# A change to a kernel

A Trainium2 kernel in raw Bass. Each change is traced through the code before it is run; then its result is given, and at the end why.

## The inputs

From the reference program:

~~~python
D_MODEL = 1024
BATCH = 1
SEQ = 1024
DEPTH = 1
DEC_BATCH = 8
DEC_SEQ = 4
PAST_LEN = 256
PAGE_SIZE = 128
HEAD_DIM = 64
W_FOX = D_MODEL // 4
W_NSA = D_MODEL // 4
W_HG = D_MODEL // 2
H_FOX = W_FOX // HEAD_DIM
H_NSA = W_NSA // HEAD_DIM
DK_HG = 128
DV_HG = 128
H_HG = W_HG // DV_HG
N_NSA_BRANCH_KV = 6
P_IN = 3 * W_FOX + H_FOX + W_NSA + N_NSA_BRANCH_KV * HEAD_DIM + 3 * H_NSA + 2 * H_HG * DK_HG + 2 * W_HG
Q_BLOCK = 128
FOX_FGATE_BIAS = 4.0
CMP_LEN = 32
CMP_STRIDE = 16
CMP_HIDDEN = 128
SLC_LEN = 64
SLC_TOPN = 16
N_LOCAL_FORCED = 2
WINDOW = 512
N_BUCKETS = 32
MAX_DIST = 128
HG_CHUNK = 64
N_EXPERTS = 16
N_GROUPS = 4
E_PER_GROUP = N_EXPERTS // N_GROUPS
TOPK = 2
D_EXPERT = 256
ALPHA = (2 * DEPTH) ** 0.25
BETA = (8 * DEPTH) ** -0.25
EPS = 1e-5
NEG = -1e30
BIG = 1e30
TINY = 1e-30
F32 = jnp.float32
kernel_name = 'hybrid_fox_nsa_hgrn2_grouped_moe_step'
~~~

The reference program's inputs, by name, type and shape:

~~~text
x_prompt: float32 [1, 1024, 1024]
x_sample: float32 [8, 4, 1024]
cache_fox_kv: float32 [1, 20, 128, 2, 4, 64]
cache_fox_logf: float32 [1, 20, 128, 4]
cache_nsa_kv: float32 [1, 20, 128, 4, 64]
state_nsa_win: float32 [1, 8, 256, 2, 64]
state_hgrn: float32 [1, 8, 4, 128, 128]
page_table: int32 [8, 2]
ln_in_g: float32 [1024]
ln_in_b: float32 [1024]
w_in: float32 [1, 1024, 3472]
b_in: float32 [1, 3472]
hg_lb_logits: float32 [1, 512]
hg_norm_g: float32 [1, 128]
nsa_cmp_w1: float32 [1, 2, 32, 64, 128]
nsa_cmp_w2: float32 [1, 2, 128, 64]
nsa_cmp_pe: float32 [1, 2, 32, 64]
rel_bias_table: float32 [32, 4]
w_out: float32 [1, 1024, 1024]
ln1_g: float32 [1, 1024]
ln1_b: float32 [1, 1024]
router_w: float32 [1024, 16]
router_bias: float32 [16]
exp_w1: float32 [1, 16, 1024, 256]
exp_w3: float32 [1, 16, 1024, 256]
exp_w2: float32 [1, 16, 256, 1024]
ln2_g: float32 [1, 1024]
ln2_b: float32 [1, 1024]
~~~

## The kernel

This version passes the check below. Parts that the changes do not touch are left out, as marked.

~~~python
import math
from contextlib import ExitStack
import numpy as np
import concourse.bass as bass
from concourse import mybir
F32 = mybir.dt.float32
I32 = mybir.dt.int32
ALU = mybir.AluOpType
ACT = mybir.ActivationFunctionType
AXX = mybir.AxisListType.X
P = 128
D = 1024
NC = D // P
# ... lines 14 to 22 left out
NE, FE = 16, 256
HR = 64
HALVES = NE + (2 * NTOK - NE) // HR
SEG = HALVES // 4
TILES = HALVES // 2
SLOTS = HALVES * HR
NLIM = -(-NTOK // HR)
assert HALVES == 4 * SEG
# ... lines 31 to 56 left out
def shape_constants():
    parts, at = [], 0
# ... lines 59 to 66 left out
    put("ident", np.eye(P))
# ... lines 68 to 95 left out
    put("limits", np.tile(np.where(np.arange(NLIM) > 0, np.arange(NLIM) * float(HR), -1.0), (P, 1)))
# ... lines 97 to 104 left out
    for n, m_ in enumerate(LEVELS):
# ... lines 106 to 121 left out
        self.sems, self.count, self.at = {}, {}, {}
# ... lines 123 to 133 left out
class Engine:
# ... lines 135 to 138 left out
    def at(self, event):
        key, n = self.ev.known[event] if self.ev.known else ("counting", 1)
        return self.ev.sem(key), n
# ... lines 142 to 144 left out
        self.last = self.key
# ... lines 146 to 148 left out
    def free(self, ring):
        n, depth = self.jobs.get(ring, -1) + 1, len(self.banks[ring])
        return self.at(("drained", ring, n - depth) if n >= depth else "ident_in")
    def emptied(self, ring):
        return self.at(("drained", ring, self.jobs[ring]))
    def bank(self, ring):
        n = self.jobs[ring] = self.jobs.get(ring, -1) + 1
        return self.banks[ring][n % len(self.banks[ring])]
# ... lines 157 to 168 left out
def program(nc, ctx, I, O_, known):
    ev = Events(nc, ctx, known)
    arena = ctx.enter_context(nc.sbuf_tensor("arena", [P, 53200], F32))
    banks = {r: [ctx.enter_context(nc.psum_tensor(f"{r}{n}", [P, 512], F32))[:, :] for n in range(4)] for r in ("vec", "act")}
    banks["turned"], banks["summed"] = banks["act"][0:3], banks["act"][3:4]
# ... lines 174 to 194 left out
    C = {n: consts[:, a:a + w] for n, (a, w) in CONST.items()}
    ident, ones = C["ident"], C["ones"]
# ... lines 197 to 211 left out
    tail = 53200 - 2 * 4096 - NC * NTOK
    z = Zone(tail)
    xT = z.take(NC * NTOK, NC)
    W = [z.take(4096, NC) for _ in range(2)]
    W_nkvg = Zone(z.at - 8192).take(NC * 400, NC)
# ... lines 217 to 229 left out
    lncol = zs.take(2 * NC, 2)
# ... lines 231 to 247 left out
    S = [[z.take(1024) for _ in range(2)] for _ in range(2)]
# ... lines 249 to 256 left out
    Wo = [Zone(attention_end + n * 4096).take(4096, NC) for n in (1, 0)]
    QN0 = Zone(attention_end).take(4 * SEQ, 4)
    assert attention_end + 4096 <= top
    zr = Zone(attention_end + NC * D)
    KC, VC, KCs, VCs, LFc = zr.take(64), zr.take(64), zr.take(120), zr.take(DB * 64, DB), zr.take(DB * NP * H, DB, NP)
    z = Zone(body + 4 * NTOK)
    X = z.take(NT * D, NT)
# ... lines 264 to 274 left out
    x1T = z.take(NC * NTOK, NC)
    Wgu = Zone(z.at - 4096).take(4 * NC * 512, 4, NC)
    z.take(3 * NC * 512)
    Wd = Zone(body - 4 * NTOK).take(4 * 2 * D, 4, 2)
    rbias, rw = zr.take(NE), zr.take(NC * 32, NC)
# ... lines 280 to 294 left out
    in_row, in_tile = zi.take(2 * NT * HR, 2 * NT), zi.take(2 * NT * HALVES, 2 * NT)
    zi.take(8 * TILES)
    rcmp = zi.take(HALVES * NE, HALVES)
    hid, hT = [zx.take(FE) for _ in range(2)], [zx.take(2 * P, 2) for _ in range(2)]
    eb = [zx.take(FE) for _ in range(2)]
    xg = [X[:, n, :].rearrange("p (c n) -> p c n", c=NC) for n in range(4)]
# ... lines 301 to 311 left out
    assert zx.at <= attention_end + NC * D
    zy = Zone(body + 4 * NTOK + NT * D)
    xgT = [zy.take(D, NC) for _ in range(2)]
# ... lines 315 to 323 left out
        return p[:n], p[n:n + 1], p[n + 1:]
    w_view = I["w_in"][0].rearrange("(c p) n -> p c n", p=P)
    PAIRS = [(h, i, kinds) for h in range(H) for i in range(8) for kinds in (("fox", "slc"), ("win", "cmp"))]
    def unit_keys(kind, i):
        if kind == "cmp":
            return 0, min(8 * i + 7, NCMP), 1
        first = max(0, i - 4) if kind == "win" else 0
        return first * P, (i + 1 - first) * P, i + 1 - first
    def local_blocks(i):
        blocks = range(max(0, i - 4), i + 1)
        return [[b for b in blocks if b % 2 == odd] for odd in range(2)]
    def score_chunks(i, kinds):
        if kinds[0] == "win":
            even, odd = (len(b) * P for b in local_blocks(i))
            return [(0, a, n) for a, n in ((0, even), (even, odd)) if n] + [(1, 0, unit_keys("cmp", i)[1])] * (len(kinds) - 1)
        return [(j, a, min(512, unit_keys(kind, i)[1] - a)) for a in (0, 512) for j, kind in enumerate(kinds) if a < unit_keys(kind, i)[1]]
    def bias_pieces(h, i, kind, a, n):
        first, L, _ = unit_keys(kind, i)
        if kind == "fox":
            off = min(n, i * P - a)
            whole = [(0, off, cumf[h % 2][:, a:a + off])] if off > 0 else []
            return whole + ([(n - P, P, foxdiag[h % 2][:, i, :])] if a + n == L else [])
        if kind == "cmp":
            return [(0, n, skew(strip_s[h % 2], 896 - P * i + 31, [16, n]))]
        if kind == "win":
            blocks = local_blocks(i)[a > 0]
            return [(0, n, skew(strip_w[h % 2], WIN - P * i + blocks[0] * P, [2 * P, len(blocks)], [1, P]))]
        return [(0, n, strip_s[h % 2][:, 896 - P * i + a:896 - P * i + a + n])]
    def least(i, kind, j):
        return 3 + 4 * j + sum(len(bias_pieces(0, i, kind, a, n)) for k, a, n in score_chunks(i, (kind,)))
    def score_tiles(d):
# ... lines 355 to 361 stand in the diff
            ("x0_loaded", "x1_loaded", "gu0_a_loaded", "gu1_a_loaded", "gu2_a_loaded", "gu3_a_loaded", "gu0_b_loaded", "gu1_b_loaded", "gu2_b_loaded", "gu3_b_loaded", "gu_half", "d0_loaded", "d1_loaded", "d2_loaded", "d3_loaded", "xt_filled", "xt_by_act", "xt_by_vec", "gu_filled", "exp_done",
             "silu_steps", "hidden_done", "ht_filled", "ht_done", "dn_filled", "y_left", "y_right", "y0_stored", "y1_stored")}
    x1_rows = nc.dram_tensor("x1_rows", (NTOK, D), F32, kind="Internal").ap()
    y_rows = nc.dram_tensor("y_rows", (SLOTS, D), F32, kind="Internal").ap()
    block = ctx.enter_context(nc.Block())
    def bcast(src, n):
        return bass.AP(src.tensor, src.offset, [[0, P], [1, n]])
    def after(k, n):
        return not isinstance(k, int) or k >= n
    def at_position(stream, j):
        return bass.ds(j + stream * SEG, 1)
    def load_gate_up(e, stream, expert, part, **only):
        slot, one, rows_of = (stream + 1) % 4, bass.ds(expert, 1), slice(part * D // 2, (part + 1) * D // 2)
        chunks = slice(part * NC // 2, (part + 1) * NC // 2)
        for dst, src in ((Wgu[:, slot, chunks, 0:FE], I["exp_w1"]), (Wgu[:, slot, chunks, FE:], I["exp_w3"])):
            e.dma_start(dst, src[0, one, rows_of].rearrange("e (c p) f -> p (e c) f", p=P), **only).then_inc(msem[f"gu{stream}_{'ab'[part]}_loaded"], 16)
    def load_down(e, stream, expert, **only):
        slot, one = (stream + 1) % 4, bass.ds(expert, 1)
        e.dma_start(Wd[:, slot], I["exp_w2"][0, one].rearrange("e (c p) f -> p (e c) f", p=P), **only).then_inc(msem[f"d{stream}_loaded"], 16)
    @block.sync
    def _(e):
        E = Engine(ev, e, "sync")
        xp, xs = I["x_prompt"][0], I["x_sample"].rearrange("b t d -> (b t) d")
        e.dma_start(onehot[0:33, :], I["bucket_rows"]).then_inc(*E.moved("bucket_in"))
        for t in range(NT):
            e.dma_start(X1[:rows(t), t, :], xp[t * P:(t + 1) * P] if t < 8 else xs).then_inc(*E.moved(f"x{t}_in"))
            if t == 2:
                e.dma_start(ident, I["consts"][:, 0:P]).then_inc(*E.moved("ident_in"))
                for n, name in enumerate(("ln_in_g", "ln_in_b")):
                    e.dma_start(lncol[:, n, :], I[name].rearrange("(c p) -> p c", p=P), allow_slow_non_contiguous=True).then_inc(*E.moved("lncol_in"))
        b = I["b_in"][0]
# ... lines 393 to 457 left out
        e.wait_ge(*E.at("VC ready"))
# ... lines 459 to 466 left out
        def load_wo(half, chunks):
            cols, name = slice(half * 512, half * 512 + 512), f"wo{half}_in"
            if chunks.start < 4:
                e.dma_start(Wo[half][0:64, chunks, :], wo_rows[0][:, chunks, cols]).then_inc(*E.moved(name))
                e.dma_start(Wo[half][64:128, chunks, :], wo_rows[1][:, chunks, cols]).then_inc(*E.moved(name))
            else:
                e.dma_start(Wo[half][:, chunks, :], wo_rows[2][:, chunks.start - 4:chunks.stop - 4, cols]).then_inc(*E.moved(name))
        load_wo(0, slice(0, 4))
        load_wo(0, slice(4, 8))
# ... lines 476 to 479 left out
        for h in range(2, H):
# ... lines 481 to 484 left out
            load_wo(1, slice(2 * h - 4, 2 * h - 2))
        for h in range(2, H):
            e.wait_ge(*E.at(("queries read", h)))
            load_wo(1, slice(2 * h, 2 * h + 2))
# ... lines 489 to 521 left out
        def next_gate_up(j, p):
            first, second = ((stream, expert_at(stream, j), fresh_at(stream, j)) for stream in (p, 2 + p))
            for part, read in enumerate(("gu_half", "gu_filled")):
# ... lines 525 to 535 left out
        with e.Fori(2, SEG) as j:
# ... lines 537 to 540 left out
        next_down(SEG - 1, 1)
# ... lines 542 to 547 left out
    def _(e):
        E = Engine(ev, e, "tensor")
        E.banks = banks
# ... lines 551 to 558 left out
        e.wait_ge(*E.at("ident_in"))
        def turn_normal(g):
            for t in GROUPS[g]:
                e.wait_ge(*E.at(("x normal", t)))
            for c in range(NC):
# ... lines 564 to 566 left out
                for n, t in enumerate(GROUPS[g]):
                    r = rows(t)
                    last = e.transpose(bk[:, n * P:n * P + r], X1[:r, t, c * P:(c + 1) * P], ident[:r, :r])
                last.then_inc(*E.filled(ring, ("x transposed pe", g)))
        def project(k, m, third):
# ... lines 572 to 575 left out
            for c in range(NC):
                last = mm(bk[:, 0:n], W[k % 2][:, c, m * P:(m + 1) * P], xT[:, c, a:a + n], start=c == 0, stop=c == NC - 1)
            last.then_inc(*E.filled("act", ("w_in used", k)))
        def project_values(h):
            for tiles in (range(0, 4), range(4, 8), range(8, 9)):
                e.wait_ge(*E.free("vec"))
                bk = E.bank("vec")
                for t in tiles:
                    r, o = rows(t), t % 4 * P
                    for c in range(NC):
                        last = mm(bk[:r, o:o + P], xT[:, c, t * P:t * P + r], W[h % 2][:, c, 3 * P:4 * P], start=c == 0, stop=c == NC - 1)
                last.then_inc(*E.filled("vec", ("w_in used", h)))
        def sample_tile(w, width, k):
# ... lines 589 to 591 left out
            for c in range(NC):
                for g in range(4):
                    last = mm(bk[NS * g:NS * g + NS, 0:n], xT[:, c, SEQ:], w[:, c, g * n:(g + 1) * n], start=c == 0, stop=c == NC - 1)
            last.then_inc(*E.filled("vec", ("w_in used", k)))
        def token_tile(t, w, width, k):
# ... lines 597 to 601 left out
            for c in range(NC):
                last = mm(bk[:r, 0:width], xT[:, c, t * P:t * P + r], w[:, c, 0:width], start=c == 0, stop=c == NC - 1)
# ... lines 604 to 606 left out
        for n, piece in enumerate(pieces_of(0)):
            if n < 3:
                e.wait_ge(*E.at(("xT ready", n)))
# ... lines 610 to 616 left out
        for h in range(H):
# ... lines 618 to 621 left out
            for l in range(8):
                for x in [("level q", h, l), ("level k", h, l)] if l < 7 else [("k", h), ("projected", h, 0)]:
                    e.wait_ge(*E.at(x))
                for g in range(2):
                    e.wait_ge(*E.free("vec"))
                    bk = E.bank("vec")
                    for c in range(4):
                        ch = slice((4 * g + c) * P, (4 * g + c + 1) * P)
# ... lines 630 to 639 left out
            for g in range(2):
                e.wait_ge(*E.free("act"))
                bk = E.bank("act")
                for c in range(4):
                    last = e.transpose(bk[:, c * P:(c + 1) * P], ke[:, (4 * g + c) * P:(4 * g + c + 1) * P], ident)
# ... lines 645 to 647 left out
            e.transpose(bk[:NS, 0:P], ke[:, SEQ:], ident).then_inc(*E.filled("act"))
            e.wait_ge(*E.at(("KeT", h)))
            e.wait_ge(*E.at(("V ready", h)))
# ... lines 651 to 689 left out
        def turn_keys(t):
# ... lines 691 to 693 left out
            for h in range(H):
                last = e.transpose(bk[0:64, h * P:(h + 1) * P], fkv[:, t, h * HD:(h + 1) * HD], ident)
            last.then_inc(*E.filled("act"))
        def turn_sparse_keys(t):
# ... lines 698 to 700 left out
            for n, a in enumerate((0, 64, 256 if t % 2 else 192)):
                last = e.transpose(bk[:, n * P:(n + 1) * P], nkvg[:, t, a:a + P], ident)
            last.then_inc(*E.filled("vec"))
        def turn_cached_keys(b):
            e.wait_ge(*E.free("act"))
            bk = E.bank("act")
            for n in range(4):
                last = e.transpose(bk[:, n * P:(n + 1) * P], KVT[:, b + n // NP, n % NP, :], ident)
# ... lines 709 to 716 left out
        for t in range(NT):
            token_tile(t, W_nkvg, 400, 6)
            if t == 0:
# ... lines 720 to 722 left out
                e.transpose(bk[:, 0:32], pe_sb[0:32, :], ident[0:32, 0:32]).then_inc(*E.filled("vec"))
# ... lines 724 to 740 left out
        def compressed_keys():
            e.wait_ge(*E.at(("cmp hidden", 0)))
# ... lines 743 to 745 left out
        def compressed_values():
            e.wait_ge(*E.at(("cmp hidden", 1)))
# ... lines 748 to 764 left out
        def scores(d):
            h, i, kinds = PAIRS[d]
            for j, a, n in score_chunks(i, kinds):
# ... lines 768 to 770 left out
                s = slice(0, 64) if kind == "fox" or odd else slice(64, 128)
# ... lines 772 to 780 left out
        def transposes(d):
            h, i, kinds = PAIRS[d]
            e.wait_ge(*E.at(("probs", d)))
            for j, kind in enumerate(kinds):
                _, L, nb = unit_keys(kind, i)
                for a in range(0, nb, 4):
                    e.wait_ge(*E.free("turned"))
                    bk = E.bank("turned")
                    for c in range(min(4, nb - a)):
                        n = min(P, L)
                        last = e.transpose(bk[:n, c * P:(c + 1) * P], score_tiles(d)[j][:, (a + c) * P:(a + c) * P + n], ident)
                    last.then_inc(*E.filled("turned", ("probs turned", d)))
        def values(d):
# ... lines 794 to 804 left out
            else:
                bk = E.banks["summed"][0]
# ... lines 807 to 819 left out
        e.wait_ge(*E.at("LF ready"))
        decay_rows(0)
        E.stage("attn")
        e.wait_ge(*E.at("QT ready"))
        e.wait_ge(*E.at("queries copied"))
# ... lines 825 to 827 left out
        for d in range(n + 3):
            if d == 1:
# ... lines 830 to 833 left out
                e.wait_ge(*E.at("KC ready"))
            if d == 2:
                e.wait_ge(*E.emptied("act"))
            if d == 4:
                e.wait_ge(*E.at("VC ready"))
# ... lines 839 to 852 left out
        def project_out(t, half, between=None):
            r = rows(t)
            if t == 0:
                e.wait_ge(*E.at(f"wo{half}_in"))
            e.wait_ge(*E.free("vec"))
            bk = E.bank("vec")
            for c in range(NC):
                src = oTh[:, c - 4, t * P:t * P + r] if c >= 4 else QT[:, c, t * P:t * P + r]
                last = mm(bk[:r], src, Wo[half][:, c, :], start=c == 0, stop=c == NC - 1)
# ... lines 862 to 864 left out
        def project_samples():
# ... lines 866 to 868 left out
            for c in range(NC):
                src = oTh[:, c - 4, SEQ:NTOK] if c >= 4 else oTs[:, c, :]
                for g in range(4):
                    last = mm(bk[32 * g:32 * g + 32, 0:256], src, Wo[g // 2][:, c, g % 2 * 256:g % 2 * 256 + 256], start=c == 0, stop=c == NC - 1)
            last.then_inc(*E.filled("vec"))
        def turn_sample_keys():
            e.wait_ge(*E.free("vec"))
            bk = E.bank("vec")
            for j, src in enumerate((fkv8[:NS, 0:P], fkv8[:NS, P:2 * P], nkvg8[:NS, 64:192], nkvg8[:NS, 256:384])):
                last = e.transpose(bk[:, j * NS:(j + 1) * NS], src, ident[:NS, :NS])
            last.then_inc(*E.filled("vec"))
            e.wait_ge(*E.at("sparse_keys_in"))
            for b in range(0, DB, 2):
                e.wait_ge(*E.free("act"))
                bk = E.bank("act")
                for n in range(4):
                    last = e.transpose(bk[:, n * P:(n + 1) * P], KK[:, b + n // NP, n % NP, :], ident)
                last.then_inc(*E.filled("act"))
        def turn_fox_keys():
            e.wait_ge(*E.at("fox_cache_in"))
            for b in range(DB):
                e.wait_ge(*E.free("act"))
                bk = E.bank("act")
                for c in range(2):
                    for j in range(NP):
                        last = e.transpose(bk[:, (2 * c + j) * P:(2 * c + j + 1) * P], FoxK[:, b, j, c * P:(c + 1) * P], ident)
# ... lines 895 to 912 left out
        def sample_scores():
            e.wait_ge(*E.at("sample keys"))
            e.wait_ge(*E.at("sparse keys turned"))
            e.wait_ge(*E.at("fox keys turned"))
            group = lambda b: slice(32 * (b // 2), 32 * (b // 2) + 32)
# ... lines 918 to 927 left out
            for s, slot in ((slice(64, 128), 2), (slice(0, 64), 3)):
# ... lines 929 to 940 left out
        def turn_sample_probs():
            for k in range(4):
# ... lines 943 to 945 left out
                if k < 3:
                    e.transpose(bk[:, 0:P], Ss[k][:, 0:P], ident)
                    e.transpose(bk[:, P:2 * P], Ss[k][:, P:2 * P], ident)
                    last = e.transpose(bk[:NS, 2 * P:3 * P], Ss[k][:, 2 * P:SK], ident)
                else:
                    last = e.transpose(bk[:NCMPS, 0:P], Ss[k][:, 0:NCMPS], ident)
                last.then_inc(*E.filled("act"))
        def sample_values():
# ... lines 954 to 967 left out
            for bb in range(2):
                for j in (2, 0, 1):
                    n = NS if j == 2 else P
                    for k, new, old in ((1, slice(192, 256), slice(64, 128)), (2, slice(320, 384), slice(0, 64))):
# ... lines 972 to 979 left out
        def turn_sample_sums():
# ... lines 981 to 983 left out
            for n in range(4):
                last = e.transpose(bk[:, n * P:(n + 1) * P], fox_sums[:, n * P:(n + 1) * P], ident)
# ... lines 986 to 988 left out
            e.transpose(bk[:, 0:P], sparse_sums, ident).then_inc(*E.filled("vec"))
        def turn_x1(t):
            e.wait_ge(*E.at(("x1", t)))
            r = rows(t)
            for half in range(2):
                ring = "act" if half else "vec"
                e.wait_ge(*E.free(ring))
                bk = E.bank(ring)
                for c in range(4):
                    last = e.transpose(bk[:, c * P:c * P + r], X[:r, t, (4 * half + c) * P:(4 * half + c + 1) * P], ident[:r, :r])
                last.then_inc(*E.filled(ring, ("x1 read", t)))
        def route_logits(g):
# ... lines 1001 to 1008 left out
            for c in range(NC):
                o = slice(32 * (c % 4), 32 * (c % 4) + 32)
                last = mm(bk[o, 0:n], rw[:, c, :], x1T[:, c, a:a + n], start=c < 4, stop=c >= 4)
            last.then_inc(*E.filled("act"))
        def late_logits(tiles, bk):
            for t in tiles:
# ... lines 1015 to 1017 left out
                for c in range(NC):
                    o = slice(32 * (c % 4), 32 * (c % 4) + 32)
                    last = mm(bk[o, a:a + n], rw[:, c, :], x1T[:, c, t * P:t * P + n], start=c < 4, stop=c >= 4)
            return last
        def sum_logits(g):
# ... lines 1023 to 1025 left out
            for n, t in enumerate(ROUTED[g]):
# ... lines 1027 to 1051 left out
            if t == 6:
                sum_logits(1)
        project_samples()
        project_out(7, 0)
        turn_x1(6)
        project_out(7, 1)
        turn_x1(8)
        ahead = E.jobs["act"] + 2
        e.wait_ge(*E.at(("drained", "act", ahead - len(banks["act"]))))
        late_logits((6, 8), banks["act"][ahead % len(banks["act"])])
        turn_x1(7)
        e.wait_ge(*E.free("act"))
        late_logits((7,), E.bank("act")).then_inc(*E.filled("act"))
        sum_logits(2)
        e.wait_ge(*E.at("choices"))
        e.wait_ge(*E.free("vec"))
        bk = E.bank("vec")
        n = NT * NE
        mm(bk[:, 0:n], C["before"], rm.rearrange("p t n -> p (t n)"), start=True, stop=False)
        mm(bk[:, 0:n], ones, csum[:, 0:NT, :].rearrange("p t n -> p (t n)"), start=False, stop=True)
        mm(bk[:, n:n + NE], ones, csum[:, NT, :], start=True, stop=True).then_inc(*E.filled("vec"))
        e.wait_ge(*E.free("vec"))
        bk = E.bank("vec")
        for x in range(2 * NT):
            e.wait_ge(*E.at(("rows placed", x // NT)))
            last = mm(bk[0:HR, 0:HALVES], in_row[:, x, :], in_tile[:, x, :], start=x == 0, stop=x == 2 * NT - 1)
        last.then_inc(*E.filled("vec"))
        e.wait_ge(*E.emptied("act"))
        e.wait_ge(*E.at("turns counted"))
        n = TILES * 8
        mm(order_bank[:, 0:n], C["before"], in_turn.rearrange("p k t -> p (k t)"), start=True, stop=False)
        mm(order_bank[:, 0:n], ones, before_it.rearrange("p k t -> p (k t)"), start=False, stop=True)
        mm(order_bank[:, n:n + TILES], ones, upto[:, :, 7], start=True, stop=True).then_inc(*E.done("turns summed"))
        def turn_rows(k, b, buffer):
            e.wait_ge(msem[f"x{b}_loaded"], 8 * k - 8 * b + 16)
# ... lines 1087 to 1101 stand in the diff
            if after(k, 1):
                e.wait_ge(msem["hidden_done"], k)
            for part, read in enumerate(("gu_half", "gu_filled")):
                for g in range(2):
                    e.wait_ge(msem[f"gu{2 * g + p}_{'ab'[part]}_loaded"], 32 * j + 32)
                for c in range(part * NC // 2, (part + 1) * NC // 2):
                    for g in range(2):
                        o, slot = slice(HR * g, HR * g + HR), (2 * g + p + 1) % 4
                        last = mm(gu_bank[p][o], xgT[p][:, c, o], Wgu[:, slot, c, :], start=c == 0, stop=c == NC - 1)
                last.then_inc(msem[read], 1)
        def down(k, j, p):
            e.wait_ge(msem["ht_done"], k + 2)
            for g in range(2):
                e.wait_ge(msem[f"d{2 * g + p}_loaded"], 16 * j + 16)
            for half, done in enumerate(("y_left", "y_right")):
                e.wait_ge(msem[done], k + 1)
                for f in range(2):
                    for g in range(2):
                        o, slot = slice(HR * g, HR * g + HR), (2 * g + p + 1) % 4
                        last = mm(dn_bank[half][o], hT[p][:, f, o], Wd[:, slot, f, half * 512:(half + 1) * 512], start=f == 0, stop=f == 1)
                last.then_inc(msem["dn_filled"], 1)
        turn_rows(0, 0, 0)
        turn_rows(1, 1, 1)
        gate_up(0, 0, 0)
        e.wait_ge(*E.at("places known"))
        for t in range(8):
            last = mm(order_bank[:, 256:296], in_place[:, t, :], ordered[:, t].rearrange("p v n -> p (v n)"), start=t == 0, stop=t == 7)
        last.then_inc(*E.done("order known"))
        def two_tiles(i, odd):
            turn_rows(2 * i + 2, 0, 0 if odd else 2)
            turn_hidden(2 * i, 0)
            gate_up(2 * i + 1, i, 1)
            down(2 * i, i, 0)
            turn_rows(2 * i + 3, 1, 1 if odd else 3)
# ... lines 1136 to 1145 stand in the diff
        turn_hidden(TILES - 1, 1)
        down(TILES - 1, SEG - 1, 1)
    @block.scalar
    def _(e):
        E = Engine(ev, e, "scalar")
        E.banks = banks
        act = e.activation
        def roots(g):
            r = rstd[:, GROUPS[g][0]:GROUPS[g][-1] + 1]
            e.wait_ge(*E.at(("variances", "ln0", g)))
            act(r, r, ACT.Sqrt).then_inc(*E.done(("rstd", "ln0", g)))
        def turned(g, rings=("vec", "act")):
            a, n = GROUPS[g][0] * P, sum(rows(t) for t in GROUPS[g])
            for c in range(NC):
                if c == 6 and g < 2:
                    roots(g + 1)
                ring = "act" if c % 2 else "vec"
                if ring in rings:
                    e.wait_ge(*E.full(ring))
                    bk = E.job(ring)
                    act(xT[:, c, a:a + n], bk[:, 0:n], ACT.Identity, bias=lncol[:, 1, c:c + 1], scale=lncol[:, 0, c:c + 1]).then_inc(*E.drained(ring, ("xT ready", g)))
        def transposed(dst, tag, tiles=range(NT)):
            for t in tiles:
                r = rows(t)
                e.wait_ge(*E.full("act"))
                bk = E.job("act")
                e.copy(dst[:, 4:8, t * P:t * P + r], bk.rearrange("p (c n) -> p c n", c=4)[:, :, 0:r]).then_inc(*E.drained("act", tag))
        E.stage("ln0")
        e.wait_ge(*E.at(("eps", 0)))
        act(rstd[:, 0:1], eps_col, ACT.Sqrt).then_inc(*E.done("root table"))
        roots(0)
# ... lines 1177 to 1182 left out
        turned(0)
        turned(1)
        e.wait_ge(*E.at("bcol_in"))
        E.stage("hgrn")
        def projected(k, m, third):
# ... lines 1188 to 1199 left out
            last.then_inc(*E.drained("act", "QT ready"))
# ... lines 1201 to 1207 left out
        for n, piece in enumerate(pieces_of(0)):
            projected(*piece)
            if n == 0:
                turned(2, ("act",))
# ... lines 1212 to 1214 left out
        for h in range(H):
# ... lines 1216 to 1220 left out
            if h == H - 1:
                e.wait_ge(*E.at("bcolq ready"))
# ... lines 1223 to 1238 left out
            for g in range(2):
                e.wait_ge(*E.full("act"))
                bk = E.job("act")
                e.copy(KeT[:, 4 * g:4 * g + 4, :], bk.rearrange("p (c n) -> p c n", c=4)).then_inc(*E.drained("act"))
            e.wait_ge(*E.full("act"))
            bk = E.job("act")
            e.copy(KeT[:NS, 8, :], bk[:NS, 0:P]).then_inc(*E.drained("act", ("KeT", h)))
            if h < H - 1:
                softplus(h + 1)
            for a, n in CHUNKS:
                e.wait_ge(*E.full("act"))
                bk = E.job("act")
                e.copy(oraw[:, a:a + n], bk[:, 0:n]).then_inc(*E.drained("act"))
# ... lines 1252 to 1265 left out
        for t in range(8):
            e.wait_ge(*E.full("act"))
            bk = E.job("act")
            e.copy(KT[0:64, :, t * P:(t + 1) * P], bk[0:64].rearrange("p (c n) -> p c n", c=4)).then_inc(*E.drained("act", "KT by act"))
        for b in range(0, DB, 2):
# ... lines 1271 to 1273 left out
            for kv in range(2):
                turned = bk[64 * kv:64 * kv + 64].rearrange("p (w r two) -> p two r w", r=8, two=2)
                for odd in range(2):
                    last = e.copy(tokens2[64 * odd:64 * odd + 64, kv, :, at:at + PAST // 8], turned[:, odd])
# ... lines 1278 to 1286 left out
        e.wait_ge(*E.at("QT ready"))
        for h in range(H):
            e.copy(QN0[0:64, h, :], QT[64:128, h, :]).then_inc(*E.done("queries copied"))
# ... lines 1290 to 1294 left out
        def compressed_keys():
            e.wait_ge(*E.full("act"))
            bk = E.job("act")
            e.copy(KC[64:128, 0:NCMP], bk[64:128, 0:NCMP]).then_inc(*E.done())
            e.copy(KCs[64:128, :], bk[64:128, NCMP:HALF_GELU]).then_inc(*E.drained("act", "KC ready"))
# ... lines 1300 to 1302 left out
        def sums(d):
# ... lines 1304 to 1306 left out
            e.copy(QT[:, h, i * P:(i + 1) * P], bk[:, 0:P]).then_inc(*E.done(("sums copied", d)))
        for it in range(n + 3):
# ... lines 1309 to 1314 left out
            if 0 <= d < n:
                h, i, kinds = PAIRS[d]
                for j, kind in enumerate(kinds):
                    _, L, nb = unit_keys(kind, i)
                    w = min(P, L)
                    for a in range(0, nb, 4):
                        k = min(4, nb - a)
                        e.wait_ge(*E.full("turned"))
                        bk = E.job("turned")
                        if d >= 2:
                            e.wait_ge(*E.at(("values", d - 2)))
                        e.copy(turned_tiles(d)[j][:w, a:a + k, :], bk[:w, 0:k * P].rearrange("p (c n) -> p c n", c=k)).then_inc(*E.drained("turned", ("pt", d, j)))
            if it >= 4 and it % 2 == 0:
                sums(it - 3)
            if it < n:
                h, i, kinds = PAIRS[it]
                for j, kind in enumerate(kinds):
                    _, L, _ = unit_keys(kind, i)
# ... lines 1333 to 1342 left out
        def sparse_keys_turned():
            for b in range(0, DB, 2):
                e.wait_ge(*E.full("act"))
                bk = E.job("act")
                e.copy(KK[:, b:b + 2].rearrange("p b j n -> p (b j n)"), bk).then_inc(*E.drained("act", "sparse keys turned"))
        def fox_keys_turned():
            for b in range(DB):
                e.wait_ge(*E.full("act"))
                bk = E.job("act")
                e.copy(FoxK[:, b].rearrange("p j n -> p (j n)"), bk).then_inc(*E.drained("act", "fox keys turned"))
# ... lines 1353 to 1357 left out
        def sample_probs_turned():
            for k in range(4):
                e.wait_ge(*E.full("act"))
                bk = E.job("act")
                if k < 3:
                    e.copy(PTs[k][:, 0:2, 0:P], bk[:, 0:2 * P].rearrange("p (c n) -> p c n", c=2)).then_inc(*E.done())
                    e.copy(PTs[k][:NS, 2, 0:P], bk[:NS, 2 * P:3 * P]).then_inc(*E.drained("act"))
                else:
                    e.copy(PTs[k][:NCMPS, 0, 0:P], bk[:NCMPS, 0:P]).then_inc(*E.drained("act", "sample PT"))
        def logit_parts(g):
# ... lines 1368 to 1370 left out
            e.copy(parts[:, 0:n], bk[:, 0:n]).then_inc(*E.drained("act", ("logit parts", g)))
# ... lines 1372 to 1380 left out
                last = act(rs[:NS, 8, :], bk[:NS, full * NE:n * NE], ACT.Exp, scale=-1.0)
            last.then_inc(*E.drained("act", ("router exp", g)))
        def deviation_of(t):
            e.wait_ge(*E.at(("variance", "ln1", t)))
            act(rstd[:rows(t), t:t + 1], rstd[:rows(t), t:t + 1], ACT.Sqrt).then_inc(*E.done(("deviation", "ln1", t)))
        for t in SERVED[:-1]:
            if t == 1:
                sparse_keys_turned()
            if t == 2:
                fox_keys_turned()
                sample_exps()
            if t == 4:
                sample_probs_turned()
            if t == 5:
                transposed(x1T, ("x1T by act", 0), ROUTED[0])
            if t == 6:
                logit_parts(0)
                router_exp(0)
                transposed(x1T, ("x1T by act", 1), ROUTED[1])
                logit_parts(1)
                router_exp(1)
            rstd_of("ln1", t)
            if t == 8:
                transposed(x1T, ("x1T by act", 6), [6])
                act(spare[:, 0:1], eps_col, ACT.Sqrt).then_inc(*E.done())
        deviation_of(7)
        act(spare[:, 1:2], eps_col, ACT.Exp).then_inc(*E.done())
        transposed(x1T, ("x1T by act", 8), [8])
        transposed(x1T, ("x1T by act", 7), [7])
        logit_parts(2)
        router_exp(2)
        def rows_turned(k, b):
# ... lines 1413 to 1419 stand in the diff
                e.wait_ge(msem["hidden_done"], k)
# ... lines 1421 to 1427 stand in the diff
        gate_exp(0, 0)
        def deviation(n):
            r = P if n < 8 else NS
            e.wait_ge(*E.at(("variance", "ln2", n)))
            act(rstd[:r, n:n + 1], mv[:r, n, 1:2], ACT.Sqrt, bias=eps_out[:r]).then_inc(*E.done(("deviation", n)))
        def first_weighed(n):
            r, weight = (P, order_c[:, 0, n:n + 1]) if n < 8 else (NS, c12[:NS, 0, n:n + 1])
            e.wait_ge(*E.at(("gathered", n)))
            act(pair[n][0][:r], pair[n][0][:r], ACT.Copy, scale=weight).then_inc(*E.done(("first weighed", n)))
        def two_tiles(i):
            for b in range(2):
                k = 2 * i + 1 + b
                rows_turned(k + 1, b)
                hidden_turned(k - 1, b)
                if isinstance(k, int) and k >= FIRST + 3:
                    deviation(k - FIRST - 3)
                gate_exp(k, 1 - b)
                if isinstance(k, int) and k >= FIRST + 2:
                    first_weighed(k - FIRST - 2)
        two_tiles(0)
        with e.Fori(1, FIRST // 2 + 1) as i:
            two_tiles(i)
        for i in range(FIRST // 2 + 1, TILES // 2 - 1):
            two_tiles(i)
        hidden_turned(TILES - 2, 0)
        deviation(TILES - FIRST - 4)
        gate_exp(TILES - 1, 1)
        first_weighed(TILES - FIRST - 3)
        hidden_turned(TILES - 1, 1)
        deviation(TILES - FIRST - 3)
        for n in range(TILES - FIRST - 2, NT):
# ... lines 1459 to 1461 left out
    def _(e):
        E = Engine(ev, e, "vector")
        E.banks = banks
        tt, ts, stt, cp = e.tensor_tensor, e.tensor_scalar, e.scalar_tensor_tensor, e.tensor_copy
# ... lines 1466 to 1475 left out
        for g, tiles in enumerate(GROUPS):
            for t in tiles:
                r = rows(t)
                e.wait_ge(*E.at(f"x{t}_in"))
                for half in range(2):
                    e.bn_stats(stats[:r, t, 6 * half:6 * half + 6], X1[:r, t, 512 * half:512 * half + 512]).then_inc(*E.done())
# ... lines 1482 to 1508 left out
        for c in range(0, NC, 2):
# ... lines 1510 to 1525 left out
        ts(bcolq[:, 0, :], bcolq[:, 0, :], HD ** -0.5, None, ALU.mult).then_inc(*E.done("bcolq ready"))
# ... lines 1527 to 1529 left out
        for h in range(H):
# ... lines 1531 to 1557 left out
            for l in range(10):
# ... lines 1559 to 1568 left out
                if l == 1:
# ... lines 1570 to 1576 left out
                    tt(V[:NS, 8, :], bk[:NS, 0:P], b_v[:NS, h * P:(h + 1) * P], ALU.add).then_inc(*E.drained("vec", ("V ready", h)))
# ... lines 1578 to 1625 left out
        for t in range(NT):
# ... lines 1627 to 1629 left out
            if t == 8:
                for g in range(4):
                    s, o = slice(NS * g, NS * g + NS), slice(g * P, (g + 1) * P)
                    ins = tt(fkv8[:NS, o], bk[s, 0:P], b_fkv[s, o], ALU.add)
                    ins.then_inc(*(E.done() if g < 3 else E.drained("vec", ("fkv", t), "fkv ready")))
                continue
            tt(fkv[:, t, :], bk[:r], b_fkv[:r], ALU.add).then_inc(*E.drained("vec", ("fkv", t), "fkv ready"))
        e.memset(tmp9, 0.0).then_inc(*E.done())
        def pairs_of(bk, n, at):
            for kv in range(2):
                turned = bk[64 * kv:64 * kv + 64, 0:n].rearrange("p (w r two) -> p two r w", r=8, two=2)
                for odd in range(2):
                    last = cp(tokens2[64 * odd:64 * odd + 64, kv, :, at // 16:(at + n) // 16], turned[:, odd])
                    last.then_inc(*E.done(*([("pairs by vec", kv)] if odd else [])))
        def sparse_keys_turned(t):
# ... lines 1645 to 1648 left out
            s = slice(0, 64) if t % 2 else slice(64, 128)
            cp(KW[s, t // 2 * P:(t // 2 + 1) * P], bk[s, 2 * P:3 * P]).then_inc(*E.drained("vec", "KT by vec"))
        for t in range(NT):
# ... lines 1652 to 1654 left out
            if t == 8:
                for g in range(4):
                    s, o = slice(NS * g, NS * g + NS), slice(g * 100, g * 100 + 100)
                    ins = tt(nkvg8[:NS, o], bk[s, 0:100], b_nkvg[s, o], ALU.add)
                    ins.then_inc(*(E.done() if g < 3 else E.drained("vec", ("nkvg", t), "nkvg ready")))
                sparse_keys_turned(t - 2)
                continue
            tt(nkvg[:, t, :], bk[:r, 0:400], b_nkvg[:r], ALU.add).then_inc(*E.drained("vec", ("nkvg", t), "nkvg ready"))
# ... lines 1663 to 1671 left out
        e.wait_ge(*E.at("nkvg ready"))
# ... lines 1673 to 1680 left out
        stt(LF, tmp9[:, :, 0:4], 0.0, LF, ALU.min, ALU.subtract).then_inc(*E.done("LF ready"))
# ... lines 1682 to 1684 left out
        for n, g in enumerate((1, 2, 0)):
# ... lines 1686 to 1703 left out
        def gelu_outer(kv):
# ... lines 1705 to 1711 left out
            tt(x, x, u, ALU.mult).then_inc(*E.done(("cmp hidden", kv)))
        def compressed_values():
# ... lines 1714 to 1718 left out
            cp(VCs[:NCMPS], bk[:NCMPS].rearrange("p (b d) -> p b d", b=DB)).then_inc(*E.drained("vec", "VC ready"))
# ... lines 1720 to 1732 left out
        def scores(d):
            h, i, kinds = PAIRS[d]
            sm_ = small[:, d % 4]
            if d >= 4:
                e.wait_ge(*E.at(("probs turned", d - 4)))
# ... lines 1738 to 1742 left out
            for j, a, n in score_chunks(i, kinds):
# ... lines 1744 to 1747 left out
                for x, (o, w, bias) in enumerate(pieces):
# ... lines 1749 to 1759 left out
        def normalise(d):
# ... lines 1761 to 1767 left out
            for j, kind in enumerate(kinds):
                s = score_tiles(d)[j][:, 0:unit_keys(kind, i)[1]]
                ts(s, s, sm_[:, 2 + j:3 + j], None, ALU.mult).then_inc(*E.done(("probs", d)))
        def add_halves(d):
# ... lines 1772 to 1774 left out
            e.wait_ge(*E.at(("sums copied", d)))
# ... lines 1776 to 1798 left out
        def sample_operands():
# ... lines 1800 to 1802 left out
            for h in range(H):
                s = slice(64 * (h % 2), 64 * (h % 2) + 64)
                q = QTs[:, h, :].rearrange("p (b q) -> p b q", q=DS)
                cp(skew(QSall[s, h // 2, :], 4 * h, [16, DB], [1, DS]), q[0:64]).then_inc(*E.done())
                for s in (slice(0, 64), slice(64, 128)):
# ... lines 1808 to 1867 left out
        def sample_outputs():
            e.wait_ge(*E.full("vec"))
            bk = E.job("vec")
            for h in range(H):
                s = slice(64 * (h % 2), 64 * (h % 2) + 64)
# ... lines 1873 to 1882 left out
        def add_residual(t, half):
            r = rows(t)
            x = X[:r, t, half * 512:(half + 1) * 512]
# ... lines 1886 to 1890 left out
            e.bn_stats(stats[:r, t, 6 * half:6 * half + 6], x).then_inc(*E.done())
        def add_sample_residual():
# ... lines 1893 to 1899 left out
            for half in range(2):
                e.bn_stats(stats[:NS, 8, 6 * half:6 * half + 6], X[:NS, 8, 512 * half:512 * half + 512]).then_inc(*E.done())
# ... lines 1902 to 1928 left out
        def route(tiles):
            o, n = slice(tiles[0], tiles[-1] + 1), len(tiles)
# ... lines 1931 to 2012 left out
        step(ts(cnt, cnt, float(HR), None, ALU.mult))
        tt(slot, bk[:, 0:NT * NE].rearrange("p (t n) -> p t n", n=NE), cnt.unsqueeze(1).to_broadcast(b3), ALU.add).then_inc(*E.drained("vec"))
        e.wait_ge(*E.own())
        for n, r in enumerate((r1, r2)):
# ... lines 2017 to 2021 left out
        for dst, whole, op, by in ((tile_of, tile_int, ALU.logical_shift_right, 6), (row_of, row_int, ALU.bitwise_and, HR - 1)):
            step(ts(whole, i18, by, None, op))
            step(cp(dst, whole))
        for n in range(2):
            x = slice(n * NT, (n + 1) * NT)
            for dst, width, at in ((in_tile, HALVES, tile_of), (in_row, HR, row_of)):
# ... lines 2028 to 2034 left out
        cp(row_token[0:HR], bk[0:HR, 0:TILES]).then_inc(*E.done())
        cp(row_token[HR:P], bk[0:HR, TILES:HALVES]).then_inc(*E.drained("vec", "row tokens"))
        e.wait_ge(*E.own())
        for n in ("hidden_done", "ht_done", "y_left", "y_right"):
            e.sem_inc(msem[n], 1)
        step(ts(over_turn, tile_of, float(SEG), 1.0 - 2 * SEG, ALU.is_ge, ALU.mult))
        step(stt(turn, tile_of, 2.0, over_turn, ALU.mult, ALU.add))
        for limit, less in ((2 * SEG, 2 * SEG + 1), (3 * SEG, 2 * SEG - 1)):
            step(ts(over_turn, tile_of, float(limit), -float(less), ALU.is_ge, ALU.mult))
            step(tt(turn, turn, over_turn, ALU.add))
        step(tt(last_turn, turn[:, 0:8], turn[:, NT:NT + 8], ALU.max))
        e.memset(marks, 1.0).then_inc(*E.done())
        e.wait_ge(*E.own())
        e.memset(skew(marks, 0, [8, TILES]), 0.0).then_inc(*E.done())
        step(ts(over_turn, tile_of, 2.0 * SEG, float(HR), ALU.is_ge, ALU.mult))
        step(stt(over_turn, turn, float(P), over_turn, ALU.mult, ALU.add))
        step(tt(turn_slot, over_turn, row_of, ALU.add))
        step(cp(i18, turn_slot))
        slots = turn_slot.rearrange("p (n t) -> p n t", n=2)
        w = [P, TILES, 8]
        step(tt(in_turn, C["iota"][:, 0:TILES].unsqueeze(2).to_broadcast(w), last_turn.unsqueeze(1).to_broadcast(w), ALU.is_equal))
        step(e.tensor_tensor_scan(upto.rearrange("p k t -> p (k t)"), marks, in_turn.rearrange("p k t -> p (k t)"), 0.0, ALU.mult, ALU.add))
        step(tt(before_it, upto, in_turn, ALU.subtract), "turns counted")
        tn = [P, HALVES, NE]
        step(tt(rcmp, cum.unsqueeze(1).to_broadcast(tn), C["iota"][:, 0:HALVES].unsqueeze(2).to_broadcast(tn), ALU.is_le))
        step(e.tensor_reduce(ek, rcmp, AXX, ALU.add))
        step(ts(ek, ek, NE - 1.0, None, ALU.min))
        step(cp(ek_int, ek))
        step(tt(change[:, 1:], ek[:, 1:], ek[:, 0:HALVES - 1], ALU.not_equal))
        step(cp(change_int[:, 1:], change[:, 1:]), "changes known")
        def rows_turned(k, b):
# ... lines 2066 to 2072 stand in the diff
            ts(eb[b], eb[b], 1.0, None, ALU.add).then_inc(msem["silu_steps"], 1)
            e.wait_ge(msem["silu_steps"], 3 * k + 1)
            e.reciprocal(eb[b], eb[b]).then_inc(msem["silu_steps"], 1)
            e.wait_ge(msem["silu_steps"], 3 * k + 2)
            tt(eb[b], eb[b], g, ALU.mult).then_inc(msem["silu_steps"], 1)
            e.wait_ge(msem["silu_steps"], 3 * k + 3)
            tt(hid[b], eb[b], u, ALU.mult).then_inc(msem["hidden_done"], 1)
        def output(k, b, buffer):
            rows_ = xg[buffer].rearrange("p c n -> p (c n)")
            if after(k, 2):
                e.wait_ge(msem[f"y{b}_stored"], 8 * k - 8 * b)
            for half, done in enumerate(("y_left", "y_right")):
                e.wait_ge(msem["dn_filled"], 2 * k + 1 + half)
                stt(ysb[b][:, half, :], rows_[:, half * 512:half * 512 + 512], ALPHA, dn_bank[half], ALU.mult, ALU.add).then_inc(msem[done], 1)
        def places():
            w = [P, TILES, 8]
            e.wait_ge(*E.at("turns summed"))
            step(cp(totals, order_bank[:, TILES * 8:TILES * 9]))
            step(e.tensor_tensor_scan(starts, ones[:, 0:TILES], totals, 0.0, ALU.mult, ALU.add))
            step(tt(starts, starts, totals, ALU.subtract))
            step(tt(before_it, order_bank[:, 0:TILES * 8].rearrange("p (k t) -> p k t", t=8), starts.unsqueeze(2).to_broadcast(w), ALU.add))
            step(tt(before_it, before_it, in_turn, ALU.mult))
            step(e.tensor_reduce(place, before_it.rearrange("p k t -> p t k"), AXX, ALU.add))
            step(cp(place_int, place))
            step(ts(tile8_int, place_int, 7, None, ALU.logical_shift_right))
            step(ts(row8_int, place_int, P - 1, None, ALU.bitwise_and))
            step(cp(place_tile, tile8_int))
            step(cp(place_row, row8_int))
            w = [P, 8, P]
            step(tt(in_place, C["iota"].unsqueeze(1).to_broadcast(w), place_row.unsqueeze(2).to_broadcast(w), ALU.is_equal))
            w = [P, 8, 8]
            for v, column in enumerate((C["token_id"], slots[:, 0], slots[:, 1], c12[:, 0], c12[:, 1])):
# ... lines 2105 to 2110 left out
        def weighed_sum(n):
# ... lines 2112 to 2116 left out
            for half in range(2):
                e.bn_stats(stats[:r, n, 6 * half:6 * half + 6], b[:, 512 * half:512 * half + 512]).then_inc(*E.done())
# ... lines 2119 to 2130 left out
        for n, r in enumerate((r1, r2)):
# ... lines 2132 to 2139 left out
        e.wait_ge(*E.at("order known"))
        step(cp(order_int, order_bank[:, 256:280].rearrange("p (v n) -> p v n", v=3)))
        step(cp(order_c, order_bank[:, 280:296].rearrange("p (v n) -> p v n", v=2)), "order ready")
        def two_tiles(i, odd):
            for b in range(2):
                k = 2 * i + 1 + b
                rows_turned(k + 1, b)
                if isinstance(k, int) and k >= FIRST + 3:
                    norm(k - FIRST - 3)
                silu(k, 1 - b)
                output(k - 1, b, 2 * odd + b)
                if isinstance(k, int) and k >= FIRST + 2:
                    weighed_sum(k - FIRST - 2)
        two_tiles(0, False)
        with e.Fori(0, FIRST // 4) as i:
            two_tiles(2 * i + 1, True)
            two_tiles(2 * i + 2, False)
        for i in range(FIRST // 2 + 1, TILES // 2 - 1):
            two_tiles(i, i % 2 == 1)
# ... lines 2159 to 2168 left out
    def _(e):
        E = Engine(ev, e, "gpsimd")
# ... lines 2171 to 2196 left out
        e.wait_ge(*E.at("fkv ready"))
        e.wait_ge(*E.at("nkvg ready"))
        e.wait_ge(*E.at("LF ready"))
# ... lines 2200 to 2209 left out
        for d, (h, i, kinds) in enumerate(PAIRS):
# ... lines 2211 to 2227 left out
        def fetch(k):
            e.indirect_dma_start(xg[k % 4].rearrange("p c n -> p (c n)"), None, x1_rows,
                                 bass.IndirectOffsetOnAxis(ap=row_token[:, k % 2 * SEG + k // 2:k % 2 * SEG + k // 2 + 1], axis=0)).then_inc(msem[f"x{k % 2}_loaded"], 16)
# ... lines 2231 to 2248 left out
        for k in range(TILES):
            if k + 2 < TILES:
                e.wait_ge(msem["xt_filled"], 2 * k + 2)
# ... lines 2252 to 2254 left out
            if k == FIRST + 1:
                e.wait_ge(*E.at("order ready"))
# ... lines 2257 to 2293 left out
~~~

## The check

Each version is built for the chip and then run in the instruction-level simulator with its race detector on. The run must end, and the outputs must be finite and agree with the reference within bounds. A version can fail by a data race, a semaphore race, a deadlock, NaN or inf, wrong values, a read of memory that it has not written, or a refusal by the build. The simulator fills memory that was never written with NaN and refuses most reads of bytes that still belong to an earlier tile.

## Change 1, to the kernel above

~~~diff
--- before.py
+++ after.py
@@ -355,7 +355,8 @@
         return Sw[d // 2 % 2] if d % 2 else S[d // 2 % 2]
     def turned_tiles(d):
         return PTw if d % 2 else PT
-    xt_bank, ht_bank = (banks["act"][0], banks["vec"][0]), banks["act"][1]
+    xt_bank, ht_bank = (banks["act"][0], banks["vec"][0]), (banks["act"][1][:, 0:P], banks["act"][3][:, 3 * P:])
+    row_halves = slice(0, HR), slice(HR, P)
     gu_bank, dn_bank = (banks["vec"][1], banks["vec"][2]), (banks["act"][2], banks["vec"][3])
     order_bank = banks["act"][3]
     msem = {n: ctx.enter_context(nc.semaphore(f"moe_{n}")) for n in
@@ -1087,15 +1088,20 @@
             if after(k, 1):
                 e.wait_ge(msem["xt_by_act"], k)
                 e.wait_ge(msem["xt_by_vec"], k)
-            for half in range(2):
-                for c in range(4):
-                    last = e.transpose(xt_bank[half][:, c * P:(c + 1) * P], xg[buffer][:, 4 * half + c, :], ident)
-                last.then_inc(msem["xt_filled"], 1)
+            for c in range(NC):
+                for half, r in enumerate(row_halves):
+                    last = e.transpose(xt_bank[half][:, c * HR:(c + 1) * HR], xg[buffer][r, c, :], ident[r, r])
+                    if c == NC - 1:
+                        last.then_inc(msem["xt_filled"], 1)
         def turn_hidden(k, b):
             e.wait_ge(msem["hidden_done"], k + 2)
             e.wait_ge(msem["ht_done"], k + 1)
-            e.transpose(ht_bank[:, 0:P], hid[b][:, 0:P], ident)
-            e.transpose(ht_bank[:, P:2 * P], hid[b][:, P:2 * P], ident).then_inc(msem["ht_filled"], 1)
+            if k == 0:
+                e.wait_ge(*E.at("order ready"))
+            for f in range(2):
+                for half, r in enumerate(row_halves):
+                    last = e.transpose(ht_bank[half][:, f * HR:(f + 1) * HR], hid[b][r, f * P:(f + 1) * P], ident[r, r])
+            last.then_inc(msem["ht_filled"], 1)
         def gate_up(k, j, p):
             e.wait_ge(msem["xt_by_act"], k + 1)
             e.wait_ge(msem["xt_by_vec"], k + 1)
@@ -1136,10 +1142,8 @@
             turn_hidden(2 * i + 1, 1)
             gate_up(2 * i + 2, i + 1, 0)
             down(2 * i + 1, i, 1)
-        two_tiles(0, False)
-        with e.Fori(0, SEG // 2 - 1) as i:
-            two_tiles(2 * i + 1, True)
-            two_tiles(2 * i + 2, False)
+        for i in range(TILES // 2 - 1):
+            two_tiles(i, i % 2 == 1)
         turn_hidden(TILES - 2, 0)
         gate_up(TILES - 1, SEG - 1, 1)
         down(TILES - 2, SEG - 1, 0)
@@ -1413,7 +1417,7 @@
             e.wait_ge(msem["xt_filled"], 2 * k + 1)
             if after(k, 2):
                 e.wait_ge(msem["gu_filled"], k - 1)
-            e.copy(xgT[b][:, 0:4, :], xt_bank[0].rearrange("p (c n) -> p c n", c=4)).then_inc(msem["xt_by_act"], 1)
+            e.copy(xgT[b][:, :, 0:HR], xt_bank[0].rearrange("p (c n) -> p c n", c=NC)).then_inc(msem["xt_by_act"], 1)
         def gate_exp(k, b):
             e.wait_ge(msem["gu_filled"], k + 1)
             if after(k, 1):
@@ -1421,7 +1425,9 @@
             act(eb[b], gu_bank[b][:, 0:FE], ACT.Exp, scale=-1.0).then_inc(msem["exp_done"], 1)
         def hidden_turned(k, b):
             e.wait_ge(msem["ht_filled"], k + 1)
-            e.copy(hT[b], ht_bank[:, 0:2 * P].rearrange("p (c n) -> p c n", c=2)).then_inc(msem["ht_done"], 1)
+            for half, r in enumerate(row_halves):
+                last = e.copy(hT[b][:, :, r], ht_bank[half].rearrange("p (c n) -> p c n", c=2))
+            last.then_inc(msem["ht_done"], 1)
         e.wait_ge(*E.at("row tokens"))
         rows_turned(0, 0)
         rows_turned(1, 1)
@@ -2066,7 +2072,7 @@
             e.wait_ge(msem["xt_filled"], 2 * k + 2)
             if after(k, 2):
                 e.wait_ge(msem["gu_filled"], k - 1)
-            cp(xgT[b][:, 4:8, :], xt_bank[1].rearrange("p (c n) -> p c n", c=4)).then_inc(msem["xt_by_vec"], 1)
+            cp(xgT[b][:, :, HR:], xt_bank[1].rearrange("p (c n) -> p c n", c=NC)).then_inc(msem["xt_by_vec"], 1)
         def silu(k, b):
             g, u = gu_bank[b][:, 0:FE], gu_bank[b][:, FE:]
             e.wait_ge(msem["exp_done"], k + 1)
~~~

### Trace

1. Hunks in order.
- Hunk 1: `ht_bank` becomes two slices, `act[1][:, 0:128]` and `act[3][:, 384:512]`; `act[3]` is also `order_bank`. `row_halves` is 0:64 and 64:128.
- Hunk 2: `turn_rows` transposes 64-row halves into `xt_bank[half]`, 64 columns per chunk, and moves the `xt_filled` increments. `turn_hidden` transposes halves into `ht_bank[half]` and adds a wait on "order ready" at `k == 0`.
- Hunk 3: the tensor `Fori` becomes a Python loop.
- Hunk 4: the scalar copy now writes `xgT[b][:, :, 0:HR]`.
- Hunk 5: `hidden_turned` becomes two scalar copies, with one increment on the last.
- Hunk 6: the vector copy now writes `xgT[b][:, :, HR:]`.

2. Constants. `NS * g` for g up to 3 fills 128 partitions and 8 x 4 sample tokens give NS = 32, so NTOK = 1056. HALVES = 16 + 2096 // 64 = 48, SEG = 12, TILES = 24.

3. Operand legality in `turn_rows`. The input `xg[buffer][r, c, :]` is 64 partitions by 128 columns and the output is 128 partitions by 64 columns. For half 1 both `xg[...][64:128]` and `ident[64:128, 64:128]` start at partition 64, and that block of `np.eye(P)` is a 64 x 64 identity. The Trainium skill, "TensorE: Matmul & The Clock Gate", states that the row tile follows the start partition of both operands at 0/32/64/96 and the column tile follows the output's start; here these are 64 and 0. Columns run to 8 x 64 = 512 fp32, exactly one bank.

4. Do two row tiles share a bank? The Trainium skill, "PSUM — Partial Sum Buffer", warns that different row tiles must not write one bank at the same time. In `turn_rows` tile row 0 writes only `act[0]` and tile row 64 only `vec[0]`. In `turn_hidden` row 0 writes `act[1]` and row 64 writes `act[3]`. The neighbours are `gate_up` (`vec[1]`, `vec[2]`) and `down` (`act[2]`, `vec[3]`), which use other banks. Successive calls write each bank from the same row tile. The one full-array writer of a shared bank is the order matmul into `act[3]`, taken up in step 8.

5. Values in `xgT`. `xt_bank[0]` column c*64+n holds row n of chunk c, and the view `c=NC` is [128, 8, 64], matching `xgT[b][:, :, 0:HR]`. `xt_bank[1]` holds rows 64 to 127 and goes to `[:, :, HR:]`. So `xgT[b][p, c, n]` is feature c*128+p of row n, as before. Scalar and vector write disjoint elements, and `gate_up` waits on both `xt_by_act >= k+1` and `xt_by_vec >= k+1`.

6. `xt_filled` counts. At c = 7, half 0 increments first and half 1 second: values 1, 2 for k = 0; 25, 26 for k = 12; 47, 48 for k = 23. Scalar waits 2k+1, raised by the last write to `act[0]`. The only later transpose writes `vec[0]`, so scalar's read meets no writer in its bank. Vector waits 2k+2, raised by the last write to `vec[0]`. The PSUM page states that matmuls start and complete in program order, so each increment covers the earlier writes. The gpsimd wait 2k+2 still covers every read of `xg`. The next overwrite of either bank stays behind `xt_by_act >= k` and `xt_by_vec >= k`.

7. Values in `hT`. `ht_bank[half]` is 128 columns, f*64+n holding row n of that half, features f*128 onward. The view `c=2` is [128, 2, 64], matching `hT[b][:, :, r]`. `down` reads `hT[p][:, f, o]` with the same 64-column halves. All four transposes write distinct columns and nothing accumulates, so cleared written-bits do no harm to them.

8. Does the new use of `act[3]` collide with `order_bank`? Earlier users write columns 0:192 and 192:216 ("turns summed") and 256:296 ("order known"); the new slice is 384:512, byte-disjoint but the same bank. Vector reads the bank in `places()`, then in `cp(order_int, ...)` and `cp(order_c, ...)`, the latter carrying "order ready". Each earlier read is a `step` on vector ahead of that one. `turn_hidden(0, 0)` waits "order ready" before its first transpose. "order ready" follows vector's wait on "order known", so the accumulation group t = 0..7 has completed, and no transpose falls inside it. Later calls follow on the same tensor queue. No printed line reads `order_bank` after "order ready"; `first_weighed` reads `order_c`, in SBUF.

9. Does `if k == 0` work? Inside a `Fori`, k would be symbolic. Hunk 3 makes every k a Python integer, so the test is true once, in `two_tiles(0, False)`.

10. Loop equivalence. Before: `two_tiles(0, False)`, then i = 0..4 gave indices 1 to 10 with odd true on odd indices. After: `range(11)` gives 0 to 10 with `i % 2 == 1`. With integer k, `after(k, 1)` holds for k = 2 to 23, so all waits remain. The x waits are 8k-8b+16: 32 for k = 2, b = 0, and 192 for k = 23, b = 1. The Trainium skill does not say what limit holds on unrolled instruction count.

11. Can the new wait deadlock? Tensor issues `turn_rows(0)`, `turn_rows(1)`, `gate_up(0)`, the order matmuls, `turn_rows(2)`, then waits. Vector needs only "order known" to reach "order ready" once its earlier prologue work is done, and both stand before vector's `two_tiles(0, False)`. Tensor raises "order known" before the new wait. `turn_rows(2)` needs `xt_by_vec >= 2`, which `gate_up(1)` and the old code also required before that loop's `silu(1)`; the vector prologue lines are left out. Vector work ahead of "order ready" cannot have depended on `turn_hidden(0)` unless through `ht_filled`, which only scalar's `hidden_turned` waits on in the printed lines, or through work that tensor issues behind it. No cycle is formed.

12. `hidden_turned`. The wait `ht_filled >= k+1` is raised by the last of four transposes, covering both banks. The two copies read different banks and write disjoint columns of `hT[b]`, so neither depends on the other. Only the second increments `ht_done`. The PSUM page states that the ScalarE queue is strict FIFO; the kernel's use of a last increment rests on that order. `ht_done` starts at 1 and reaches k+2 after tile k: `turn_hidden(k)` waits k+1, so both banks are drained from tile k-1, and `down(k)` waits k+2. The overwrite of `hT[b]` at tile k comes after `ht_filled` k+1, raised by a transpose issued after `down(k-2)`'s matmuls, which complete in order. Vector touches neither `act[1]` nor `act[3]` in its loop.

13. Weighing. Layouts, counts and loop indices agree, and row tiles are kept in separate banks. The riskiest new access is the transpose into `act[3][:, 384:512]` against vector's reads of `order_bank`, closed by `e.wait_ge(*E.at("order ready"))`. The residual risks are the single `ht_done` increment over two copies and a build refusal of the 64-row transposes. The version is expected to pass.

Verdict before the run: it passes the check (chance of passing: 80 in 100).

### Result

The version passed the check. It also gave the right result on a Trainium2 chip.

## Why change 1 passed

A near version failed with a data race:

~~~text
PsumBankConflict: PSUM bank conflict (core 0): PE WRITE(act3) and the earlier DVE READ(act3) both use PSUM bank 7, partitions 0-31, and nothing orders them: the earlier instruction is DVE instruction #1554 and engine PE is only synchronized with DVE instructions through #1553.
Prior Instruction I-11261 : DVE TensorCopy wait:S[p5_by_tensor]>=73 out=[dt.int32@arena_set+47555:[[53200, 128], [1, 24]]] in=[dt.float32@act3_set+256:[[512, 128], [1, 24]]]  update:S[p5_by_vector]++1
[cut]
~~~

From that version to this one:

~~~diff
--- before.py
+++ after.py
@@ -1085,10 +1085,8 @@
         mm(order_bank[:, n:n + TILES], ones, upto[:, :, 7], start=True, stop=True).then_inc(*E.done("turns summed"))
         def turn_rows(k, b, buffer):
-            loaded, turned = (n if isinstance(n, int) else e.snap(n) for n in (8 * k - 8 * b + 16, k))
-            e.wait_ge(*E.at("ident_in"))
-            e.wait_ge(msem[f"x{b}_loaded"], loaded)
+            e.wait_ge(msem[f"x{b}_loaded"], 8 * k - 8 * b + 16)
             if after(k, 1):
-                e.wait_ge(msem["xt_by_act"], turned)
-                e.wait_ge(msem["xt_by_vec"], turned)
+                e.wait_ge(msem["xt_by_act"], k)
+                e.wait_ge(msem["xt_by_vec"], k)
             for c in range(NC):
                 for half, r in enumerate(row_halves):
@@ -1097,8 +1095,8 @@
                         last.then_inc(msem["xt_filled"], 1)
         def turn_hidden(k, b):
-            hidden, copied = (n if isinstance(n, int) else e.snap(n) for n in (k + 2, k + 1))
-            e.wait_ge(*E.at("ident_in"))
-            e.wait_ge(msem["hidden_done"], hidden)
-            e.wait_ge(msem["ht_done"], copied)
+            e.wait_ge(msem["hidden_done"], k + 2)
+            e.wait_ge(msem["ht_done"], k + 1)
+            if k == 0:
+                e.wait_ge(*E.at("order ready"))
             for f in range(2):
                 for half, r in enumerate(row_halves):
@@ -1145,8 +1143,6 @@
             gate_up(2 * i + 2, i + 1, 0)
             down(2 * i + 1, i, 1)
-        two_tiles(0, False)
-        with e.Fori(0, SEG // 2 - 1) as i:
-            two_tiles(2 * i + 1, True)
-            two_tiles(2 * i + 2, False)
+        for i in range(TILES // 2 - 1):
+            two_tiles(i, i % 2 == 1)
         turn_hidden(TILES - 2, 0)
         gate_up(TILES - 1, SEG - 1, 1)
~~~

The weak point is `ht_bank[1]`, `banks["act"][3][:, 3 * P:]`, which puts transposes into the bank that is also `order_bank`. Vector still reads columns 256:280 and 280:296 there, and the transposes write 384:512. The Trainium skill, "PSUM — Partial Sum Buffer", gives the deciding rule: two engines must not access one bank × quadrant at once, even at different addresses. The message applies the same rule.

`if k == 0: e.wait_ge(*E.at("order ready"))` keeps the two apart. That event is raised by `cp(order_c, ...)`, the last printed vector read of the bank, which follows `step(cp(order_int, ...))`. Later `turn_hidden` calls stand behind this wait on the tensor queue.

The near version lacks the wait. Its message names I-11261, reading `act3_set+256` for 24 elements, which is `cp(order_int, order_bank[:, 256:280]...)`. The PE write is cut; it is likely the half 1 transpose of `turn_hidden(0, 0)`. There `hidden_done >= 2` was the only fresh wait on vector. It likely accounts for the sync through #1553, one short of the copy at #1554.

The same copy stands in the original kernel, where `ht_bank` was `act[1]` alone and no printed line wrote `act[3]` after "order known". The near version on a chip: not run.

The trace in hindsight. Step 8 decided it, naming the shared bank and the "order ready" wait.

Step 4's "The one full-array writer of a shared bank" is false: the three "turns summed" matmuls also write `act[3]`, at columns 0:216. Step 8 covers them.

Step 6's "covers every read of `xg`" holds only for the transposes: vector's `output` also reads `xg[buffer]`, later than they do, and `xt_filled` does not count that read. The change leaves that read as it was.

Step 11's "Vector needs only" and step 8's order of `places()` rested on left-out vector lines. Step 12 took completion order from "strict FIFO", which the page states only for the queue.

The build accepted the 64-row transposes and the unrolled loop, and no deadlock arose. The single `ht_done` increment raised no race and gave right values on the chip, which does not prove it for every timing.

To carry over. When a change places a new TensorE output in spare columns of a PSUM bank that another engine still reads, check that the first new write waits on the event of that engine's last read of the bank. Disjoint columns within one bank and quadrant do not separate the accesses.
